# Encoder layer with three attention branches and a gated convolutional feed-forward

A Trainium2 kernel in Tile, and a series of changes to it. Each change is traced through the code, then its result is given.

The kernel normalises and modulates the tokens, runs twelve attention heads in three families, gates and merges the branches, projects the result, and ends with an up and a down projection computed by a seven-product block scheme. In the token projections each fp32 operand is split into a high and a low part, and TensorE sums three products of the parts in PSUM. The output projection runs in three rounds of token blocks: `proj_tokens` fills the banks, `normed` adds the result to `x1`, and `second_norm` turns each block into the left operands of the up projection. Tiles live in tagged pools with fixed slot counts, such as nine for `k4`, five for `e`, four for `w4` and three for `raw`. The framework derives the semaphores from tile accesses, and slots of a tag are handed out in the order of first writes in the code.

## The inputs

The reference program's inputs, by name, type and shape:

~~~text
x: float32 [1, 1024, 1024]
c: float32 [1, 1024]
w_ada: float32 [1, 1024, 6144]
b_ada: float32 [1, 6144]
norm_g: float32 [1, 4, 1024]
w_in: float32 [1, 1024, 5320]
b_gate: float32 [1, 3, 1024]
rel_table: float32 [1, 4, 257]
b_forget: float32 [1, 4]
w_branch: float32 [1, 3, 256, 1024]
w_out: float32 [1, 1024, 1024]
w_up: float32 [1, 1024, 5632]
conv_w: float32 [1, 3, 2816]
conv_b: float32 [1, 2816]
w_down: float32 [1, 2816, 1024]
~~~

## The kernel

This version passes the check below. Parts that the changes do not touch are left out, as marked.

~~~python
from contextlib import ExitStack
import concourse.bass as bass
import concourse.tile as tile
from concourse import mybir
from concourse._compat import with_exitstack
F32 = mybir.dt.float32
F32R = mybir.dt.float32r
BF = mybir.dt.bfloat16
I32 = mybir.dt.int32
AF = mybir.ActivationFunctionType
OP = mybir.AluOpType
PSUM = bass.MemoryType.PSUM
DRAM = bass.MemoryType.DRAM
P = 128
S = 1024
D = 1024
KD = D // P
NB = S // P
HALF = 512
DH = 64
NF = 2816 // P
N_IN = 5320
TOPK = 256
EPS = 1e-6
N_RAW, N_E, N_K4, N_B4, N_STK, N_PT, N_BI, N_P4 = 3, 5, 9, 7, 4, 2, 1, 12
AHEAD = 1
N_T2 = 3
N_FIRST = 2
UP_POS = 3
PRIO_S = 0
N_LATE = 2
D_AHEAD = 2
D_LOAD = 2
YG_POOL = (2, 2, 2, 2, 2, 2, 2, 1)
D_POOL = (2, 4, 5)
PRIO_N = 60
N_BANKS = {"d": 2, "s": 3, "n": 3}
N_EARLY = 12
RATE_IDX = 0.3
PRIO = 0
FPRIO = 30
PULLS = (1, 0.7, 0.7, 1.25, 1.25, 0, 0)
RATES = (0.45,) * 6
NEG = -1e30
C_QA, C_KA, C_VA = 0, 256, 512
C_QB, C_KB, C_VB, C_FB = 768, 1024, 1280, 1536
C_QC, C_KC, C_VC = 1540, 1796, 1860
C_QI, C_KI, C_WI, C_ZG = 1924, 2180, 2244, 2248
@with_exitstack
def encoder_layer(ctx: ExitStack, tc: tile.TileContext, x, w_ada, w_in, w_branch, w_out, w_up, w_down,
# ... lines 51 to 56 left out
    def dump(name, ap):
        if dbg and name in dbg:
            nc.sync.dma_start(dbg[name], ap)
    const = ctx.enter_context(tc.tile_pool(name="const", bufs=1))
    hp = ctx.enter_context(tc.tile_pool(name="hp", bufs=2))
    rawp = ctx.enter_context(tc.tile_pool(name="rawp", bufs=N_RAW))
    w4p = ctx.enter_context(tc.tile_pool(name="w4p", bufs=4))
    k4p = ctx.enter_context(tc.tile_pool(name="k4p", bufs=N_K4))
    small = ctx.enter_context(tc.tile_pool(name="small", bufs=4))
    psum = ctx.enter_context(tc.tile_pool(name="psum", bufs=2, space=PSUM))
    dram = ctx.enter_context(tc.tile_pool(name="dram", bufs=1, space=DRAM))
    x1_spill = dram.tile([S, D], F32, name="x1_spill")
    y_spill = dram.tile([3, 2, P, S], F32, name="y_spill")
    qc_spill = dram.tile([2, P, S], F32, name="qc_spill")
    M_spill = dram.tile([KD, P, 2, S], F32, name="M_spill")
    u_spill = dram.tile([NF, P, S], F32, name="u_spill")
    gate_spill = dram.tile([N_EARLY, P, S], F32, name="gate_spill")
    hh = hp.tile([P, KD, S], F32R, tag="h", name="hh")
    hl = hp.tile([P, KD, S], F32R, tag="h", name="hl")
    def raw4(name, shape=(P, 1024), dt=F32):
        return rawp.tile(list(shape), dt, tag="raw", name=name, bufs=N_RAW)
    def e4(name, shape=(P, 1024), dt=F32):
        return rawp.tile(list(shape), dt, tag="e", name=name, bufs=N_E)
    def k4(name, dt=F32, shape=(P, 1024)):
        return k4p.tile(list(shape), dt, tag="k4", name=name)
    def w4(name, shape):
        return w4p.tile(list(shape), F32R, tag="w4", name=name)
    def bank(tag, name):
        return psum.tile([P, HALF], F32, tag=tag, name=name, bufs=N_BANKS[tag])
    def sm(name, cols=1, dt=F32):
        return small.tile([P, cols], dt, tag=f"sm{cols}", name=name, bufs=40 if cols == 1 else 6)
    scp = ExitStack()
    sc_pool = scp.enter_context(tc.tile_pool(name="scores", bufs=1))
    bf_b = sc_pool.tile([P, 4], F32, name="bf_b")
    far = sc_pool.tile([P, 4], F32, name="far")
    boot = ExitStack()
    bootp = boot.enter_context(tc.tile_pool(name="boot", bufs=1))
    va = bootp.tile([112, P], F32, name="va")
    nc.sync.dma_start(va, vec_a)
    vc = bootp.tile([88, P], F32, name="vc")
    nc.sync.dma_start(vc, vec_c)
    dist = bootp.tile([P, P], I32, name="dist")
    pool.iota(dist, pattern=[[1, P]], base=0, channel_multiplier=-1)
    summ = bootp.tile([P, P], I32, name="summ")
    pool.iota(summ, pattern=[[1, P]], base=-(P - 1), channel_multiplier=1)
    ident = const.tile([P, P], F32, name="ident")
    dve.tensor_scalar(ident, dist, 0.0, None, op0=OP.is_equal)
    cmask = sc_pool.tile([P, 2 * P], F32, name="cmask")
# ... lines 105 to 107 left out
    ident_r = sc_pool.tile([P, P], F32R, name="ident_r")
    dve.tensor_scalar(ident_r, dist, 0.0, None, op0=OP.is_equal)
    future = sc_pool.tile([P, P], F32R, name="future")
    dve.tensor_scalar(future, dist, 0.0, NEG, op0=OP.is_gt, op1=OP.mult)
    ones = sc_pool.tile([P, P], F32, name="ones")
    dve.memset(ones, 1.0)
    one = const.tile([P, 1], F32, name="one")
    dve.memset(one, 1.0)
    mhalf = const.tile([P, 1], F32, name="mhalf")
    dve.memset(mhalf, -0.5)
    cols = const.tile([P, 112], F32, name="cols")
    ccol = const.tile([P, 88], F32, name="ccol")
# ... lines 120 to 128 left out
    gate_b = const.tile([P, 24], F32, name="gate_b")
    dve.tensor_scalar(gate_b, cols[:, 88:112], 0.5, None, op0=OP.mult)
    c_act = const.tile([P, KD], F32, name="c_act")
# ... lines 132 to 134 left out
    mod = const.tile([P, 48], F32, name="mod")
    mod_b1 = const.tile([P, 48], F32, name="mod_b1")
# ... lines 137 to 139 left out
    mod_g = const.tile([P, 48], F32, name="mod_g")
# ... lines 141 to 154 left out
    def ada_steps(per_k):
        acc = small.tile([P, 2, 2, P], F32, tag="ada_acc", name="ada_acc", bufs=1)
# ... lines 157 to 172 left out
    def ada_piece(srcs, per_k):
        for acc in ada_steps(per_k):
            pass
        ada_end(srcs, acc)
    def rstd_of(ss, name):
        v = sm(name)
        dve.tensor_scalar(v, ss, 1.0 / D, EPS, op0=OP.mult, op1=OP.add)
        r = sm(name + "r")
        pool.tensor_tensor(r, v, mhalf, op=OP.pow)
        return r
    def split(raw_ap, shape, name, eng=None, alloc=None):
        hi = (alloc or w4)(name + "h", shape)
        lo = (alloc or w4)(name + "l", shape)
        act.activation(hi, raw_ap, AF.Copy)
        (eng or dve).tensor_tensor(lo, raw_ap, hi.bitcast(F32), op=OP.subtract)
        return hi, lo
    def load_cols(w, c0, name, alloc=raw4, n=P):
        raw = alloc(name, (P, KD, P))
        nc.sync.dma_start(raw[:, :, 0:n], w[:, c0:c0 + n].rearrange("(k p) c -> p k c", p=P))
        return raw
    def mm_steps(o, wh, wl, hf):
        ts_ = slice(hf * HALF, (hf + 1) * HALF)
        for k in range(KD):
            if k:
                yield
            pe.matmul(o, wh[:, k], hh[:, k, ts_], start=(k == 0), stop=False)
            pe.matmul(o, wh[:, k], hl[:, k, ts_], start=False, stop=False)
            pe.matmul(o, wl[:, k], hh[:, k, ts_], start=False, stop=(k == KD - 1))
    def mm_feat(o, wh, wl, hf):
        for _ in mm_steps(o, wh, wl, hf):
            pass
    scores = {b: sc_pool.tile([P, P * (b + 1)], F32, name=f"sc{b}") for b in range(2, NB)}
    vC = sc_pool.tile([P, NB, DH], F32, name="vC")
    wi = sc_pool.tile([P, NB, 4], F32, name="wi")
    fb = sc_pool.tile([P, NB, 4], F32, name="fb")
    logf = sc_pool.tile([P, NB, 4], F32, name="logf")
    ab = sc_pool.tile([P, NB, 4], F32, name="ab")
# ... lines 210 to 212 left out
    b4p = p1.enter_context(tc.tile_pool(name="b4p", bufs=N_B4))
    def b4(name, shape=(P, 1024), dt=F32):
        return b4p.tile(list(shape), dt, tag="b4", name=name)
    def b4r(name, shape=(P, 1024)):
        return b4(name, shape, F32R)
    k4_any = lambda n, shape: k4(n, F32, shape)
# ... lines 219 to 238 left out
    def x_norm(t):
        ss = sm(f"ss{t}")
        act.activation(junk_a, xn[t], AF.Square, accum_out=ss)
        r = rstd_of(ss, f"r{t}")
        dve.tensor_scalar(xn[t], xn[t], r, None, op0=OP.mult)
    turned = {}
    def g0_turn(k, hf):
        pt = bank("n", f"xT{k}_{hf}")
        for t in range(4):
            pe.transpose(pt[:, t * P:(t + 1) * P], xn[hf * 4 + t][:, k * P:(k + 1) * P], ident)
        turned[k, hf] = pt
    def g0_hi(k, hf):
        if not hf:
            h32[k] = b4(f"h32_{k}")
        hs = slice(hf * HALF, (hf + 1) * HALF)
        act.activation(h32[k][:, hs], turned[k, hf], AF.Identity, bias=mod[:, k:k + 1], scale=mod[:, 8 + k:9 + k])
        act.activation(hh[:, k, hs], h32[k][:, hs], AF.Copy)
    def g0_lo(k, hf):
        hs = slice(hf * HALF, (hf + 1) * HALF)
        pool.tensor_tensor(hl[:, k, hs], h32[k][:, hs], hh[:, k, hs].bitcast(F32), op=OP.subtract)
# ... lines 259 to 268 left out
    def wqi(j):
        g0.append(split(raw_qi[j], (P, KD, P), f"wqi{j}"))
    E = mybir.EngineType
# ... lines 272 to 324 left out
    dump("hh", hh.bitcast(F32))
    def rope(halves, name, scale, alloc):
        z = alloc("z_" + name)
        zs = b4("zs_" + name)
        for hf in range(2):
            act.activation(z[:, hf * HALF:(hf + 1) * HALF], halves[hf], AF.Copy, scale=scale)
        for q in range(4):
            nc.sync.dma_start(zs[q * 32:q * 32 + 32], z[(q ^ 1) * 32:(q ^ 1) * 32 + 32])
        dve.tensor_tensor(z, z, cos, op=OP.mult)
        pool.tensor_tensor(zs, zs, sin, op=OP.mult)
        dve.tensor_tensor(z, z, zs, op=OP.add)
        return z
    def stack_q(alloc, z, off, name, eng=None):
        q = alloc(name)
        own, oth = slice(off, off + 64), slice(64 - off, 128 - off)
        act.activation(q[own], z[own], AF.Copy)
        (eng or dve).tensor_tensor(q[oth], z[own], q[own].bitcast(F32), op=OP.subtract)
        return q
    def stack_k(alloc, z, off, name, eng=None):
        k1 = stack_q(alloc, z, off, name + "1", eng)
        k2 = alloc(name + "2")
        nc.sync.dma_start(k2[0:64].bitcast(F32), k1[64:128].bitcast(F32))
        nc.sync.dma_start(k2[64:128].bitcast(F32), k1[0:64].bitcast(F32))
        return k1, k2
    def qk(o, q, ks, qb, k0, n, masked=False):
        qs = q[:, qb * P:(qb + 1) * P]
        pe.matmul(o[:, 0:n], qs, ks[0][:, k0:k0 + n], start=True, stop=False)
        if masked:
            pe.matmul(o[:, n - P:n], ident_r, future, start=False, stop=False)
        pe.matmul(o[:, 0:n], qs, ks[1][:, k0:k0 + n], start=False, stop=True)
    z_qi = [rope(g0_ps[m], f"qi{m}", 1.0, b4) for m in range(2)]
    z_kk = rope(g0_ps[2], "kk", 1.0, k4)
    dump("z_qi0", z_qi[0])
    dump("z_kk", z_kk)
# ... lines 359 to 371 left out
        dve.tensor_scalar(wi[:, gs], pv[:, :, 64:68], 0.0625, None, op0=OP.mult)
        dve.tensor_copy(fb[:, gs], pv[:, :, 68:72])
    def v_weights(c0, name, alloc):
        ws = []
        for g in range(2):
            raw = raw4(f"raw_{name}{g}", (P, 4, 256))
            nc.sync.dma_start(raw, w_in[g * 512:(g + 1) * 512, c0:c0 + 256].rearrange("(k p) c -> p k c", p=P))
            ws.append(split(raw, (P, 4, 256), f"{name}{g}", pool, alloc))
        return ws
    def v_tiles(name):
        return [k4(f"{name}{g}", F32, (P, 4, 256)) for g in range(2)]
    def v_steps(ws, v, t, name):
        o = bank("d", f"{name}ps{t}")
        tk = slice(t * P, (t + 1) * P)
        for k in range(KD):
            if k and k % 2 == 0:
                yield
            hi, lo = ws[k // 4]
            pe.matmul(o[:, 0:256], hh[:, k, tk], hi[:, k % 4], start=(k == 0), stop=False)
            pe.matmul(o[:, 0:256], hh[:, k, tk], lo[:, k % 4], start=False, stop=False)
            pe.matmul(o[:, 0:256], hl[:, k, tk], hi[:, k % 4], start=False, stop=(k == KD - 1))
        act.activation(v[t // 4][:, t % 4], o[:, 0:256], AF.Copy)
        yield
    def m_tile(c0, name, evac):
        def prep():
            return split(load_cols(w_in, c0, "raw_" + name), (P, KD, P), "w" + name, pool)
        def steps(w):
            for hf in range(2):
                o = bank("d", f"{name}_{hf}")
                yield from mm_steps(o, w[0], w[1], hf)
                evac(o, hf)
                yield
        return prep, steps
    def z_tile(c0, name, scale, into, key):
        def evac(o, hf):
            if not hf:
                into[key] = k4("z_" + name)
            act.activation(into[key][:, hf * HALF:(hf + 1) * HALF], o, AF.Copy, scale=scale)
        return m_tile(c0, name, evac)
    def run_all(items, marks):
        w = items[0][0]()
        for n, (_, steps) in enumerate(items):
            w_next = items[n + 1][0]() if n + 1 < len(items) else None
            yield from steps(w)
            w = w_next
            marks.append(n)
    z_A, z_B, vA, vB, qc_parts = {}, {}, [], [], []
    def values(c0, name, into):
        def prep():
            return v_weights(c0, name, w4)
        def steps(ws):
            into.extend(v_tiles(name))
            for t in range(NB):
                yield from v_steps(ws, into, t, name)
        return prep, steps
    def gate(b, m, done):
        tg = []
        def evac(o, hf):
            if not hf:
                tg.append(k4(f"tg{b}_{m}"))
            act.activation(tg[0][:, hf * HALF:(hf + 1) * HALF], o, AF.Tanh, scale=0.5,
                           bias=gate_b[:, b * 8 + m:b * 8 + m + 1])
            if hf:
                done(tg[0])
        return m_tile(C_ZG + b * D + m * P, f"g{b}_{m}", evac)
    early = [i for i in range(3 * KD) if (i + 1) * N_EARLY // (3 * KD) > i * N_EARLY // (3 * KD)]
    def early_gate(i):
        return gate(early[i] // KD, early[i] % KD, lambda tg: nc.sync.dma_start(gate_spill[i], tg))
    def qc_tile(j):
        prep, steps = m_tile(C_QC + j * P, f"qc{j}", lambda o, hf: qc_parts.append(o))
        def with_rope(w):
            yield from steps(w)
            nc.sync.dma_start(qc_spill[j], rope(qc_parts[-2:], f"qc{j}", DH ** -0.5, b4))
        return prep, with_rope
    def z_AB(z, cq, ck, j, n):
        return [z_tile(cq + j * P, f"q{n}{j}", 1.0, z, f"q{j}"),
                z_tile(ck + j * P, f"k{n}{j}", DH ** -0.5, z, f"k{j}")]
    items = [values(C_VA, "va", vA), qc_tile(0), qc_tile(1)] + z_AB(z_A, C_QA, C_KA, 0, "a")
    n_first = len(items)
    items += z_AB(z_A, C_QA, C_KA, 1, "a") + [values(C_VB, "vb", vB)] + z_AB(z_B, C_QB, C_KB, 0, "b")
    need_B0 = len(items)
    items += z_AB(z_B, C_QB, C_KB, 1, "b")
    need_B2 = len(items)
    items += [early_gate(i) for i in range(N_EARLY)]
    marks = []
    fill = {"steps": run_all(items, marks), "rate": 0.0, "due": 0.0}
    def tick(n_tiles):
        fill["due"] += n_tiles * fill["rate"]
        while fill["due"] >= 1.0:
            fill["due"] -= 1.0
            with tc.high_priority(-FPRIO):
                next(fill["steps"], None)
    def drain(n_items):
        while len(marks) < n_items and next(fill["steps"], 0) != 0:
            pass
    k_idx = stack_k(b4r, z_kk, 64, "ki")
    def idx_q(h):
        return stack_q(b4r, z_qi[h // 2], (h % 2) * 64, f"qi{h}")
    q_next = idx_q(0)
    fill["rate"] = RATE_IDX
    for h in range(4):
        q_idx = q_next
        for b in range(NB - 1, 1, -1):
            n = P * (b + 1)
            w_h = wi[:, b, h:h + 1]
            for c0 in range(0, n, HALF):
# ... lines 478 to 483 left out
                else:
                    rl = e4(f"rl{b}_{h}", (P, HALF))
                    act.activation(rl[:, 0:w], o[:, 0:w], AF.Relu)
                    dve.scalar_tensor_tensor(sc_, rl[:, 0:w], w_h, sc_, op0=OP.mult, op1=OP.add)
                tick(w // P)
            if b == 6 and h < 3:
                q_next = idx_q(h + 1)
    for b in range(2, NB):
# ... lines 492 to 501 left out
    TB = list(range(2, NB))
    on_act = {6, 4, 3}
    lim = sc_pool.tile([P, 6], F32, name="lim")
# ... lines 505 to 507 left out
    cnt = sc_pool.tile([P, 6], F32, name="cnt")
    hit = sc_pool.tile([P, 6], I32, name="hit")
    res = sc_pool.tile([P, 6], I32, name="res")
    thr = sc_pool.tile([P, 6], I32, name="thr")
# ... lines 512 to 519 left out
    def select_keys():
        sgn = sc_pool.tile([P, 6], F32, name="sgn")
# ... lines 522 to 537 left out
        below = sc_pool.tile([P, 6], F32, name="below")
        res_f = res.bitcast(F32)
        mag = sc_pool.tile([P, 6], F32, name="mag")
# ... lines 541 to 569 left out
    def pull(n=1.0):
        owed[0] += n
        while owed[0] >= 1.0:
            owed[0] -= 1.0
            next(background, None)
# ... lines 575 to 580 left out
    stk = p2.enter_context(tc.tile_pool(name="stk", bufs=N_STK))
    ptp = p2.enter_context(tc.tile_pool(name="ptp", bufs=N_PT))
    vhp = p2.enter_context(tc.tile_pool(name="vhp", bufs=1))
    bip = p2.enter_context(tc.tile_pool(name="bip", bufs=N_BI))
    def stk_t(n):
        return stk.tile([P, 1024], F32R, tag="stk", name=n)
    def bias_t(n):
        return bip.tile([P, 1024], F32, tag="bias", name=n)
# ... lines 589 to 592 left out
    cum = sc_pool.tile([P, NB, 4], F32, name="cum")
    tot = sc_pool.tile([P, NB, 4], F32, name="tot")
# ... lines 595 to 601 left out
    def soft(hd, g):
        q, ks, name = hd["q"], hd["ks"], hd["name"]
        blocks = (2 * g, 2 * g + 1)
        st = {}
        for i in blocks:
            j0 = hd["first"](i)
            n = P * (i + 1 - j0)
            e = e4(f"{name}e{i}")
            mx = None
            bias = hd["bias"](i, n)
            for c0 in range(0, n, HALF):
                w = min(HALF, n - c0)
                o = bank("s", f"{name}s{i}")
                qk(o, q, ks, i, j0 * P + c0, w, hd["causal"] and c0 + w == n)
                m2 = sm(f"{name}m{i}")
                dve.tensor_tensor_reduce(out=e[:, c0:c0 + w], in0=o[:, 0:w], in1=bias[:, c0:c0 + w], scale=-1.0,
                                         scalar=(3e38 if mx is None else mx), op0=OP.add, op1=OP.min,
                                         accum_out=m2)
                mx = m2
            st[i] = (e, j0, n, mx)
            tick(n // P)
        rs = {}
        for i in blocks:
            e, j0, n, mx = st[i]
            rs[i] = sm(f"{name}rs{i}")
            act.activation(e[:, 0:n], e[:, 0:n], AF.Exp, scale=-1.0, bias=mx, accum_out=rs[i])
        for i in blocks:
            e, j0, n, mx = st[i]
            ri = sm(f"{name}ri{i}")
            dve.reciprocal(ri, rs[i])
            pool.tensor_scalar(e[:, 0:n], e[:, 0:n], ri, 1.0, op0=OP.mult, op1=OP.mult)
        return {i: st[i][:2] for i in blocks}
    def weigh(hd, g, probs):
# ... lines 635 to 644 left out
        for a, pr in enumerate(pairs):
# ... lines 646 to 656 left out
            ph = ptp.tile([P, HALF], F32R, tag="ph", name=f"{name}ph{g}_{a}")
            pl = ptp.tile([P, HALF], F32R, tag="pl", name=f"{name}pl{g}_{a}")
# ... lines 659 to 669 left out
    def v_split(pieces, name):
        t = vhp.tile([P, NB, P], F32R, tag="vhl", name=name)
        for ap, b0 in pieces:
            nb = ap.shape[1]
            act.activation(t[:, b0:b0 + nb, 0:64], ap, AF.Copy)
            pool.tensor_tensor(t[:, b0:b0 + nb, 64:128], ap, t[:, b0:b0 + nb, 0:64].bitcast(F32), op=OP.subtract)
        return t
    def head_A(h):
# ... lines 678 to 692 left out
        return dict(name=f"A{h}", off=off, causal=False, first=lambda i: max(0, i - 4),
                    bias=lambda i, n: ba[:, 5 * P - n:5 * P],
                    q=stack_q(stk_t, z_A[f"q{h // 2}"], off, f"Aq{h}", pool),
                    ks=stack_k(stk_t, z_A[f"k{h // 2}"], off, f"Ak{h}", pool),
                    v=lambda: v_split([(vA[g][:, :, h * 64:h * 64 + 64], g * 4) for g in range(2)], f"Av{h}"))
    def head_B(h):
        nb_ = bias_t(f"nb{h}")
        for g in range(2):
            pb = bank("d", f"Bb{h}_{g}")
            for b in range(4):
                pe.transpose(pb[:, b * P:(b + 1) * P], cum[:, g * 4 + b, h:h + 1].to_broadcast([P, P]), ident)
            act.activation(nb_[:, g * HALF:(g + 1) * HALF], pb, AF.Copy, scale=-1.0)
        off = (h % 2) * 64
        return dict(name=f"B{h}", off=off, causal=True, first=lambda i: 0,
                    bias=lambda i, n: nb_[:, 0:n],
                    q=stack_q(stk_t, z_B[f"q{h // 2}"], off, f"Bq{h}", pool),
                    ks=stack_k(stk_t, z_B[f"k{h // 2}"], off, f"Bk{h}", pool),
                    v=lambda: v_split([(vB[g][:, :, h * 64:h * 64 + 64], g * 4) for g in range(2)], f"Bv{h}"))
    C = {}
    def head_C(h):
# ... lines 713 to 716 left out
        if h % 2 == 0:
            C["z"] = k4(f"z_qc{h // 2}")
            nc.sync.dma_start(C["z"], qc_spill[h // 2])
        off = (h % 2) * 64
        def values():
            if h == 0:
                C["v"] = v_split([(vC[:, :, :], 0)], "Cv")
            return C["v"]
        return dict(name=f"C{h}", off=off, causal=False, first=lambda i: 0,
                    bias=lambda i, n: (cmask[:, P:], cmask)[i] if i < 2 else scores[i],
                    q=stack_q(stk_t, C["z"], off, f"Cq{h}", pool), ks=C["ks"], v=values)
    heads = [(f, h) for f in (head_A, head_B, head_C) for h in range(4)]
    needs = {(head_A, 2): n_first + 2, (head_B, 0): need_B0, (head_B, 2): need_B2}
    pending = []
    def finish_one():
        hd, g, probs = pending.pop(0)
        with tc.high_priority(PRIO):
            weigh(hd, g, probs)
        if g == 3 and hd["off"]:
            nc.sync.dma_start(y_spill[hd["yi"][0], hd["yi"][1]], hd["y"])
    nxt = None
    y_cur = None
    for n_h, (f, h) in enumerate(heads):
        hd = nxt or f(h)
        if h % 2 == 0:
            y_cur = k4(f"y{n_h // 2}")
        fill["rate"] = RATES[n_h // 2]
        hd["y"], hd["yi"] = y_cur, (n_h // 4, (h // 2))
        hd["vhl"] = hd["v"]()
        for g in range(4):
            with tc.high_priority(PRIO):
                pending.append((hd, g, soft(hd, g)))
            if g == 3 and n_h + 1 < len(heads):
                drain(needs.get(heads[n_h + 1], 0))
                f2, h2 = heads[n_h + 1]
                if f2 is head_C and h2 == 0:
                    pull(99)
                nxt = f2(h2)
            while len(pending) > AHEAD:
                finish_one()
            pull(PULLS[1 + n_h // 2])
    while pending:
        finish_one()
    drain(len(items))
    for b in range(2, NB):
        dump(f"mb{b}", scores[b])
    def late_gate(b, m):
        got = []
        prep, steps = gate(b, m, got.append)
        for _ in steps(prep()):
            pass
        return got[0]
    late_ones = [(i // KD, i % KD) for i in range(3 * KD) if i not in early]
    tg_ahead = {bm: late_gate(*bm) for bm in late_ones[:N_LATE]}
    p2.close()
    scp.close()
    p3 = ExitStack()
    p4p = p3.enter_context(tc.tile_pool(name="p4p", bufs=N_P4))
    def p4(name, shape=(P, 1024), dt=F32):
        return p4p.tile(list(shape), dt, tag="p4", name=name)
    def p4r(name, shape=(P, 1024)):
        return p4(name, shape, F32R)
    ada_todo = [(a, a + 1) for v in (2, 3, 4) for a in range(v * 8, v * 8 + 8, 2)]
    ada_next = None
    M = [None] * KD
    for b in range(3):
        y_s = []
        for j in range(2):
            yt = k4(f"yb{b}_{j}")
            nc.sync.dma_start(yt, y_spill[b, j])
            y_s.append(split(yt, (P, S), f"y{b}_{j}", alloc=lambda n, sh: e4(n, sh, F32R)))
        for m in range(KD):
            wb = p4r(f"wb{b}_{m}", (P, 2, 2, P))
            rb = raw4(f"wbr{b}_{m}", (P, 2, P))
            nc.sync.dma_start(rb, w_branch[b][:, m * P:(m + 1) * P].rearrange("(k p) c -> p k c", p=P))
            act.activation(wb[:, 0], rb, AF.Copy)
            dve.tensor_tensor(wb[:, 1], rb, wb[:, 0].bitcast(F32), op=OP.subtract)
            if b * KD + m in early:
                tg = k4(f"tgb{b}_{m}")
                nc.sync.dma_start(tg, gate_spill[early.index(b * KD + m)])
            else:
                tg = tg_ahead.pop((b, m), None) or late_gate(b, m)
            if b == 0:
                M[m] = p4(f"M{m}")
            for hf in range(2):
                ts_ = slice(hf * HALF, (hf + 1) * HALF)
                oy = bank("s", f"yp{b}_{m}_{hf}")
# ... lines 804 to 812 left out
            if b == 2:
                mh = k4(f"Mh{m}", F32R)
                act.activation(mh, M[m], AF.Copy, scale=0.5)
                dve.scalar_tensor_tensor(M[m].bitcast(F32R), M[m], 0.5, mh.bitcast(F32), op0=OP.mult, op1=OP.subtract)
                nc.sync.dma_start(M_spill[m][:, 0], mh.bitcast(F32))
                nc.sync.dma_start(M_spill[m][:, 1], M[m])
            if b or m:
                if ada_next is not None:
                    ada_piece(*ada_next)
                ada_next = None
# ... lines 823 to 826 left out
    opp = ctx.enter_context(tc.tile_pool(name="opp", bufs=3))
    def t2(name, shape=(P, HALF)):
        return opp.tile(list(shape), F32, tag="t2", name=name, bufs=N_T2)
    def mod_row(v, halves, banks=None):
        for g in range(2):
            o = banks[g] if banks else bank("s", f"row{v}_{g}")
            for k in range(4):
                c = v * 8 + g * 4 + k
                pe.transpose(o[:, k * P:(k + 1) * P], mod[:, c:c + 1].to_broadcast([P, P]), ident)
            act.activation(halves[g], o, AF.Copy)
    def proj_tokens(n_k, operand, w, blocks, banks, name, stagger, engs):
        tags = iter(banks)
        o = [[bank(next(tags), f"{name}o{t}{e}") for e in range(2)] for t in range(len(blocks))]
        ts_ = slice(blocks[0] * P, (blocks[-1] + 1) * P)
        ops = []
        for k in range(n_k):
            raw = raw4(f"{name}raw{k}", (P, D))
            nc.sync.dma_start(raw, w[k * P:(k + 1) * P, :])
            wh, wl = split(raw, (P, D), f"{name}w{k}", engs[k % len(engs)])
            s = operand(k, ts_)
            ops.append((s, wh, wl))
            if k < n_k - stagger:
                steps = [(k, t) for t in range(len(blocks))]
            elif k < n_k - 1:
                continue
            else:
                steps = [(kk, t) for t in range(len(blocks)) for kk in range(n_k - stagger, n_k)]
            for kk, t in steps:
                s_, wh_, wl_ = ops[kk]
                tk = slice(t * P, (t + 1) * P)
                for e in range(2):
                    es = slice(e * HALF, (e + 1) * HALF)
                    pe.matmul(o[t][e], s_[:, 0, tk], wh_[:, es], start=(kk == 0), stop=False)
                    pe.matmul(o[t][e], s_[:, 0, tk], wl_[:, es], start=False, stop=False)
                    pe.matmul(o[t][e], s_[:, 1, tk], wh_[:, es], start=False, stop=(kk == n_k - 1))
        return o
    def normed(o, g_row, x1, tmp, name):
        ss2 = sm(name + "ss2", 2)
        for e in range(2):
            act.activation(tmp[:, e * HALF:(e + 1) * HALF], o[e], AF.Square, accum_out=ss2[:, e:e + 1])
        ss = sm(name + "ss")
        dve.tensor_tensor(ss, ss2[:, 0:1], ss2[:, 1:2], op=OP.add)
        r = rstd_of(ss, name)
        for e in range(2):
            es = slice(e * HALF, (e + 1) * HALF)
            dve.scalar_tensor_tensor(tmp[:, es], o[e], r, g_row[:, es], op0=OP.mult, op1=OP.mult)
        dve.tensor_tensor(x1, x1, tmp, op=OP.add)
    G1 = k4("G1")
    mod_row(2, (G1[:, 0:HALF], G1[:, HALF:]))
    big = [hp.tile([P, 2, 2, 4, 4, P], F32R, tag="h", name=f"big{j}") for j in range(2)]
    left = {"A11": big[0][:, 0], "A12": big[0][:, 1], "A22": big[1][:, 0], "S1": big[1][:, 1]}
    for n in ("S2", "S4", "S3"):
        left[n] = opp.tile([P, 2, 4, 4, P], F32R, tag="left", name=f"left_{n}")
    def put_left(name, src, i, eng):
        t = left[name]
        act.activation(t[:, 0, i], src, AF.Copy)
        eng.tensor_tensor(t[:, 1, i], src, t[:, 0, i].bitcast(F32), op=OP.subtract)
    h_even = [None]
    def second_norm(x1, xn2, tb):
        ss = sm(f"s2_{tb}")
        act.activation(xn2, x1, AF.Square, accum_out=ss)
        r = rstd_of(ss, f"n2_{tb}")
        dve.tensor_scalar(xn2, x1, r, None, op0=OP.mult)
        h32 = k4(f"h2_{tb}", F32, (P, KD, P))
        for g in range(2):
            pt = bank("n", f"xT2_{tb}_{g}")
            for kk in range(4):
                k = g * 4 + kk
                pe.transpose(pt[:, kk * P:(kk + 1) * P], xn2[:, k * P:(k + 1) * P], ident)
            for kk in range(4):
                k = g * 4 + kk
                if kk % 2:
                    act.activation(h32[:, k], pt[:, kk * P:(kk + 1) * P], AF.Identity,
                                   bias=mod[:, 24 + k:25 + k], scale=mod[:, 32 + k:33 + k])
                else:
                    dve.tensor_scalar(h32[:, k], pt[:, kk * P:(kk + 1) * P], mod[:, 32 + k:33 + k],
                                      mod[:, 24 + k:25 + k], op0=OP.mult, op1=OP.add)
        i = tb // 2
        lo, hi = h32[:, 0:4], h32[:, 4:8]
        if tb % 2 == 0:
            h_even[0] = h32
            put_left("A11", lo, i, dve)
            put_left("A12", hi, i, pool)
            return
        even = h_even[0]
        s = {n: t2(f"{n}_{i}", (P, 4, P)) for n in ("S1", "S2", "S3", "S4")}
        dve.tensor_tensor(s["S1"], lo, hi, op=OP.add)
        pool.tensor_tensor(s["S3"], even[:, 0:4], lo, op=OP.subtract)
        put_left("A22", hi, i, pool)
        dve.tensor_tensor(s["S2"], s["S1"], even[:, 0:4], op=OP.subtract)
        put_left("S1", s["S1"], i, dve)
        dve.tensor_tensor(s["S4"], even[:, 4:8], s["S2"], op=OP.subtract)
        put_left("S2", s["S2"], i, dve)
        put_left("S4", s["S4"], i, dve)
        put_left("S3", s["S3"], i, pool)
    w0, w1, w2, cb = (ccol[:, a * NF:(a + 1) * NF] for a in range(4))
    k4_first = lambda n, shape, dt: k4(n, dt, shape)
    w4_first = lambda n, shape, dt: w4(n, shape)
    R0 = dict(B11=e4, B21=e4, T1=e4, T2=w4_first, B22=w4_first, T3=k4_first, T4=raw4)
    def up_weights(f):
        wa = load_cols(w_up, f * P, f"ua{f}")
        wg = load_cols(w_up, NF * P + f * P, f"ug{f}")
        b11, b21, b12, b22 = wa[:, 0:4], wa[:, 4:8], wg[:, 0:4], wg[:, 4:8]
        ta = w4p.tile([P, 2, 4, P], F32, tag="w4", name=f"ta{f}")
        tb = w4p.tile([P, 2, 4, P], F32, tag="w4", name=f"tb{f}")
        T1, T2, T3, T4 = ta[:, 0], ta[:, 1], tb[:, 0], tb[:, 1]
        r = {}
        def put(name, src, eng):
            if f:
                t = k4(f"r{name}_{f}", F32R, (P, 2, 4, P))
            else:
                t = R0[name](f"r{name}_{f}", (P, 2, 4, P), F32R)
            act.activation(t[:, 0], src, AF.Copy)
            eng.tensor_tensor(t[:, 1], src, t[:, 0].bitcast(F32), op=OP.subtract)
            r[name] = t
        put("B11", b11, dve)
        pool.tensor_tensor(T1, b12, b11, op=OP.subtract)
        put("B21", b21, dve)
        pool.tensor_tensor(T2, b22, T1, op=OP.subtract)
        put("T1", T1, dve)
        put("T2", T2, dve)
        put("B22", b22, pool)
        pool.tensor_tensor(T3, b22, b12, op=OP.subtract)
        put("T3", T3, dve)
        pool.tensor_tensor(T4, b21, T2, op=OP.subtract)
        put("T4", T4, dve)
        return r
    def merged(k, ts_):
        n = ts_.stop - ts_.start
        s = e4(f"m{k}_{ts_.start}", (P, 2, HALF), F32R)
        nc.sync.dma_start(s[:, :, 0:n].bitcast(F32), M_spill[k][:, :, ts_])
        return s
    late = []
    for n_p, blocks in enumerate(((0, 1, 2), (3, 4, 5), (6, 7))):
        o3 = proj_tokens(KD, merged, w_out, blocks, "ddsssn", f"wo{n_p}", 2, (pool, dve))
        done = []
        for args in late[:3 if n_p < 2 else N_FIRST]:
            second_norm(*args)
        if UP_POS == n_p == 2:
            r_first = up_weights(0)
        for t, tb in enumerate(blocks):
            x1 = k4(f"x1_{tb}")
            nc.sync.dma_start(x1, x[tb * P:(tb + 1) * P, :])
            xn2 = k4(f"xn2_{tb}")
            normed(o3[t], G1, x1, xn2, f"n1_{tb}")
            nc.sync.dma_start(x1_spill[tb * P:(tb + 1) * P, :], x1)
            done.append((x1, xn2, tb))
        if n_p == 2:
            for args in late[N_FIRST:]:
                second_norm(*args)
        late = done
    if UP_POS == 3:
        r_first = up_weights(0)
    for args in late:
        with tc.high_priority(PRIO_S):
            second_norm(*args)
    def product(o, l, r, first, last, c0, c1):
        oc = o[:, c0:c1].rearrange("p (i c) -> p i c", c=P)
        for k in range(4):
            lh, ll = (left[l][:, j, c0 // P:c1 // P, k] for j in range(2))
            pe.matmul(oc, r[:, 0, k], lh, start=(first and k == 0), stop=False, skip_group_check=True)
            pe.matmul(oc, r[:, 0, k], ll, start=False, stop=False, skip_group_check=True)
            pe.matmul(oc, r[:, 1, k], lh, start=False, stop=(last and k == 3), skip_group_check=True)
    def up_tile(f, r, parts):
        X, Y, V = bank("d", f"X{f}"), bank("s", f"Y{f}"), bank("n", f"V{f}")
        a, g = e4(f"a{f}"), e4(f"g{f}")
        for n_part, (c0, c1) in enumerate(parts):
            def view(t, odd):
                t = t.rearrange("p (i two c) -> p i two c", two=2, c=P)
                return t[:, c0 // P:c1 // P, odd]
            def ps(o):
                return o[:, c0:c1].rearrange("p (i c) -> p i c", c=P)
            p1, p5, u2 = (t2(f"{n}_{f}_{c0}") for n in ("p1", "p5", "u2"))
            product(X, "A11", r["B11"], True, True, c0, c1)
            act.activation(p1[:, c0:c1], X[:, c0:c1], AF.Copy)
            if n_part == 0:
                yield
            product(Y, "A12", r["B21"], True, True, c0, c1)
            dve.tensor_tensor(view(a, 0), ps(Y), ps(p1), op=OP.add)
            product(V, "S1", r["T1"], True, True, c0, c1)
            act.activation(p5[:, c0:c1], V[:, c0:c1], AF.Copy)
            product(X, "S2", r["T2"], False, True, c0, c1)
            act.activation(u2[:, c0:c1], X[:, c0:c1], AF.Copy)
            product(V, "S4", r["B22"], False, True, c0, c1)
            dve.tensor_tensor(view(g, 0), ps(V), ps(u2), op=OP.add)
            product(X, "S3", r["T3"], False, True, c0, c1)
            dve.tensor_tensor(view(g, 1), ps(X), ps(p5), op=OP.add)
            if n_part == len(parts) - 1:
                yield
            product(X, "A22", r["T4"], False, True, c0, c1)
            act.activation(view(a, 1), ps(X), AF.Copy)
        cv = e4(f"cv{f}")
        act.activation(cv, a, AF.Identity, bias=cb[:, f:f + 1], scale=w2[:, f:f + 1])
        dve.scalar_tensor_tensor(cv[:, 1:], a[:, 0:S - 1], w1[:, f:f + 1], cv[:, 1:], op0=OP.mult, op1=OP.add)
        dve.scalar_tensor_tensor(cv[:, 2:], a[:, 0:S - 2], w0[:, f:f + 1], cv[:, 2:], op0=OP.mult, op1=OP.add)
        act.activation(cv, cv, AF.Gelu_apprx_tanh)
        pool.tensor_tensor(cv, cv, g, op=OP.mult)
        nc.sync.dma_start(u_spill[f], cv)
    r = r_first
    before = None
    for f in range(NF):
        tile_ = up_tile(f, r, [(0, 3 * P), (3 * P, HALF)] if f == 0 else [(0, HALF)])
        next(tile_)
        if before is not None:
            for _ in before:
                pass
        if f + 1 < NF:
            r = up_weights(f + 1)
        next(tile_)
        before = tile_
        if f in (2, 4, 6, 8):
            ada_piece((38 + f, 39 + f), ada_load((38 + f, 39 + f), raw4))
    for _ in before:
        pass
    ring = hp.tile([P, KD, S], F32R, tag="h", name="ring")
    acc = hp.tile([P, NB, S], F32, tag="h", name="acc")
    a2_ring, s12, s34 = (opp.tile([P, 4, S], F32, tag="left", name=n) for n in ("a2_ring", "s12", "s34"))
    XB = [bank(t, f"X_{i}") for i, t in enumerate("ddss")]
    VB = [bank(t, f"V_{i}") for i, t in enumerate("snnn")]
    n_left = 0
    def left_slot():
        nonlocal n_left
        n_left += 1
        return ring[:, n_left % KD].rearrange("p (a b) -> p a b", a=2)
    def side(t, odd):
        return t.rearrange("p (i two c) -> p i two c", two=2, c=P)[:, :, odd]
    def left_split(src, eng):
        t = left_slot()
        hi, lo = (t[:, j].rearrange("p (i c) -> p i c", c=P) for j in range(2))
        act.activation(hi, src, AF.Copy)
        eng.tensor_tensor(lo, src, hi.bitcast(F32), op=OP.subtract)
        return t
    def right_split(src, eng, name, alloc=None):
        t = alloc(name, (P, 2, HALF)) if alloc else k4(name, F32R, (P, 2, HALF))
        act.activation(t[:, 0], src, AF.Copy)
        eng.tensor_tensor(t[:, 1], src, t[:, 0].bitcast(F32), op=OP.subtract)
        return t
    ORDER = (("A11", "B11"), ("A12", "B21"), ("S1", "T1"), ("S2", "T2"), ("S4", "B22"), ("S3", "T3"), ("A22", "T4"))
    def down_load(f, alloc_u, alloc_w):
        u = alloc_u(f"u{f}")
        nc.sync.dma_start(u, u_spill[f])
        w = alloc_w(f"wd{f}")
        nc.sync.dma_start(w, w_down[f * P:(f + 1) * P, :])
        return u, w
    w4_raw = lambda n: w4p.tile([P, S], F32, tag="w4", name=n)
    loaded = {}
    def chunk_load(c):
        for k in range(2):
            loaded[c, 0, k] = down_load(4 * c + k, e4 if c else (lambda n: a2_ring[:, k]), raw4)
        for k in range(2):
            loaded[c, 1, k] = down_load(4 * c + 2 + k, lambda n: a2_ring[:, (2 * c + 2 + k) % 4], w4_raw)
# ... lines 1078 to 1083 left out
        def total(k, t, j, name, a, b, op):
            o = t[:, j]
            if name[0] == "S":
                o = o.rearrange("p (i c) -> p i c", c=P)
            (pool if c else dve).tensor_tensor(o, src[k][a], src[k][b], op=op)
            src[k][name] = o
# ... lines 1090 to 1110 left out
    N_C = 5
    def view2(t):
        return t.rearrange("p (a b) -> p a b", a=2)
    def all_prepared():
        for c in range(N_C):
            yield from prepared(c)
    C = {n: [acc[:, 2 * i + o, e * HALF:(e + 1) * HALF] for i in range(4)]
         for n, o, e in (("C11", 0, 0), ("C12", 0, 1), ("C21", 1, 0), ("C22", 1, 1))}
    PLAN = ((XB, True, "C11"), (VB, True, "C11"), (VB, True, "C22"), (XB, False, "C12"), (VB, False, "C12"),
            (XB, False, "C22"), (XB, False, "C21"))
    fin = []
    def final_operands():
        for j, (u, w) in enumerate(last_in):
            fin.append(([left_split(side(u, 0), dve)],
                        [right_split(w[:, e * HALF:(e + 1) * HALF], dve, f"wl{j}_{e}",
                                     None if j else w4) for e in range(2)]))
        for j, (u, w) in enumerate(last_in):
            fin[j][0].append(left_split(side(u, 1), dve))
    def final_block(tb, banks):
        xr = (e4 if tb % 3 else raw4)(f"xf{tb}")
        nc.sync.dma_start(xr, x1_spill[tb * P:(tb + 1) * P, :])
# ... lines 1132 to 1192 left out
def rope_tables():
    import numpy as np
    f32 = np.float32
    inv = np.power(f32(10000.0), -np.arange(0, DH, 2, dtype=f32) / f32(DH)).astype(f32)
    ang = (np.arange(S, dtype=f32)[:, None] * inv[None, :]).astype(f32)
    c, s = np.cos(ang).astype(f32).T, np.sin(ang).astype(f32).T
    return np.concatenate([c, c, c, c]).copy(), np.concatenate([-s, s, -s, s]).copy()
# ... lines 1200 to 1212 left out
def kernel(**inputs):
# ... lines 1214 to 1218 left out
    for name, a in host_arrays(inputs).items():
        arrays[f"in_{name}"] = np.ascontiguousarray(a)
        args[name] = nc.dram_tensor(f"in_{name}", a.shape, mybir.dt.from_np(a.dtype), kind="ExternalInput").ap()
    args["out"] = nc.dram_tensor("out_0", (S, D), F32, kind="ExternalOutput").ap()
# ... lines 1223 to 1227 left out
~~~

## The check

Each version is built for the chip and then run in the instruction-level simulator with its race detector on. The run must end, and the outputs must be finite and agree with the reference within bounds. A version can fail by a data race (a PSUM bank conflict among them), a semaphore race, a deadlock, NaN or inf, wrong values, a read of memory that it has not written, or a refusal by the build. The simulator fills memory that was never written with NaN and refuses most reads of bytes that still belong to an earlier tile. Tile gives a tile its slot at its first write; tiles of one tag take their slots in the order in which the code first writes them, while other ready work may be reordered; a deadlock over slots is found when the kernel is built.

## Change 1, to the kernel above

~~~diff
--- before.py
+++ after.py
@@ -25,8 +25,6 @@
 N_RAW, N_E, N_K4, N_B4, N_STK, N_PT, N_BI, N_P4 = 3, 5, 9, 7, 4, 2, 1, 12
 AHEAD = 1
 N_T2 = 3
-N_FIRST = 2
-UP_POS = 3
 PRIO_S = 0
 N_LATE = 2
 D_AHEAD = 2
@@ -920,9 +918,8 @@
         put_left("S4", s["S4"], i, dve)
         put_left("S3", s["S3"], i, pool)
     w0, w1, w2, cb = (ccol[:, a * NF:(a + 1) * NF] for a in range(4))
-    k4_first = lambda n, shape, dt: k4(n, dt, shape)
     w4_first = lambda n, shape, dt: w4(n, shape)
-    R0 = dict(B11=e4, B21=e4, T1=e4, T2=w4_first, B22=w4_first, T3=k4_first, T4=raw4)
+    R0 = dict(B11=e4, B21=e4, T1=e4, T2=w4_first, B22=w4_first, T3=e4, T4=e4)
     def up_weights(f):
         wa = load_cols(w_up, f * P, f"ua{f}")
         wg = load_cols(w_up, NF * P + f * P, f"ug{f}")
@@ -960,10 +957,9 @@
     for n_p, blocks in enumerate(((0, 1, 2), (3, 4, 5), (6, 7))):
         o3 = proj_tokens(KD, merged, w_out, blocks, "ddsssn", f"wo{n_p}", 2, (pool, dve))
         done = []
-        for args in late[:3 if n_p < 2 else N_FIRST]:
-            second_norm(*args)
-        if UP_POS == n_p == 2:
-            r_first = up_weights(0)
+        if n_p < 2:
+            for args in late:
+                second_norm(*args)
         for t, tb in enumerate(blocks):
             x1 = k4(f"x1_{tb}")
             nc.sync.dma_start(x1, x[tb * P:(tb + 1) * P, :])
@@ -972,11 +968,10 @@
             nc.sync.dma_start(x1_spill[tb * P:(tb + 1) * P, :], x1)
             done.append((x1, xn2, tb))
         if n_p == 2:
-            for args in late[N_FIRST:]:
+            for args in late:
                 second_norm(*args)
         late = done
-    if UP_POS == 3:
-        r_first = up_weights(0)
+    r_first = up_weights(0)
     for args in late:
         with tc.high_priority(PRIO_S):
             second_norm(*args)
~~~

The change allocates `T3` and `T4` of the first up tile from `e4`, runs the pending `second_norm` calls of the last `proj_tokens` round after its `normed` calls, and fixes `up_weights(0)` after the loop. Two things are to be checked: whether `a0` and `g0` can get `e` slots while the `R0` tiles are live, and whether nine `k4` slots cover `late` plus the new `x1` and `xn2`.

`R0` sends `B11`, `B21`, `T1`, `T3` and `T4` to the `e` tag, and `N_E` is 5. Both parts of `up_tile(0, ...)` read all five, and the second part rewrites `X`, `Y` and `V` only after the first has evacuated them into `a` and `g`. `a` would be a sixth `e` tile, which is a fault. Its first write, however, follows `product(Y, "A12", ...)` over columns 0 to 384, which needs block 4 from `second_norm`. The `k4` fault comes before that.

When the last round's `normed` starts, `k4` holds `G1`, `h2_2` for block 3, and `x1_3` to `x1_5` with `xn2_3` to `xn2_5`: eight. `x1_6` is the ninth, `xn2_6` the tenth.

`G1` and `x1_6` wait for `normed` of block 6. The other seven wait for `second_norm`, coded after it. Its first instruction writes an `ss` in the one-column tag of `sm`, behind the `ss` of block 6, which needs the `Square` into `xn2_6`. The circle is closed over nine held slots.

Verdict: it deadlocks.

Result: the version deadlocked.

~~~text
DeadlockException: Deadlock detected!
Tile xn2_6_8834 (needed by I-8836, InstActivation from kernel.py::864) is waiting for a slot of tag 'k4' of pool 'k4p' (bufs=9); all of that tag's slots are held by G1_8022, h2_2_8597, x1_3_8620, x1_4_8636, x1_5_8652, x1_6_8832, xn2_3_8622, xn2_4_8638, xn2_5_8654.
Tile ug2_9341 (needed by I-9342, InstDMACopy from kernel.py::189) is waiting for a slot of tag 'raw' of pool 'rawp' (bufs=3); all of that tag's slots are held by ua1_9108, ua2_9339, ug1_9110.
If the tiles on a line above must be live at the same time, raise bufs= for their tag or give some of them another tag.
  line 1218, in kernel: with tile.TileContext(nc) as tc:
~~~

## Change 2, to the kernel above

~~~diff
--- before.py
+++ after.py
@@ -25,8 +25,6 @@
 N_RAW, N_E, N_K4, N_B4, N_STK, N_PT, N_BI, N_P4 = 3, 5, 9, 7, 4, 2, 1, 12
 AHEAD = 1
 N_T2 = 3
-N_FIRST = 2
-UP_POS = 3
 PRIO_S = 0
 N_LATE = 2
 D_AHEAD = 2
@@ -922,7 +920,7 @@
     w0, w1, w2, cb = (ccol[:, a * NF:(a + 1) * NF] for a in range(4))
     k4_first = lambda n, shape, dt: k4(n, dt, shape)
     w4_first = lambda n, shape, dt: w4(n, shape)
-    R0 = dict(B11=e4, B21=e4, T1=e4, T2=w4_first, B22=w4_first, T3=k4_first, T4=raw4)
+    R0 = dict(B11=e4, B21=e4, T1=e4, T2=w4_first, B22=w4_first, T3=k4_first, T4=k4_first)
     def up_weights(f):
         wa = load_cols(w_up, f * P, f"ua{f}")
         wg = load_cols(w_up, NF * P + f * P, f"ug{f}")
@@ -959,24 +957,19 @@
     late = []
     for n_p, blocks in enumerate(((0, 1, 2), (3, 4, 5), (6, 7))):
         o3 = proj_tokens(KD, merged, w_out, blocks, "ddsssn", f"wo{n_p}", 2, (pool, dve))
-        done = []
-        for args in late[:3 if n_p < 2 else N_FIRST]:
+        for args in late:
             second_norm(*args)
-        if UP_POS == n_p == 2:
+        late = []
+        if n_p == 2:
             r_first = up_weights(0)
         for t, tb in enumerate(blocks):
             x1 = k4(f"x1_{tb}")
             nc.sync.dma_start(x1, x[tb * P:(tb + 1) * P, :])
             xn2 = k4(f"xn2_{tb}")
-            normed(o3[t], G1, x1, xn2, f"n1_{tb}")
+            with tc.high_priority(PRIO_N if n_p == 2 else 0):
+                normed(o3[t], G1, x1, xn2, f"n1_{tb}")
             nc.sync.dma_start(x1_spill[tb * P:(tb + 1) * P, :], x1)
-            done.append((x1, xn2, tb))
-        if n_p == 2:
-            for args in late[N_FIRST:]:
-                second_norm(*args)
-        late = done
-    if UP_POS == 3:
-        r_first = up_weights(0)
+            late.append((x1, xn2, tb))
     for args in late:
         with tc.high_priority(PRIO_S):
             second_norm(*args)
~~~

The change moves `T4` to `k4_first`, runs every pending `second_norm` before `normed`, calls `up_weights(0)` ahead of the last round's `normed`, and raises that `normed`'s priority. Two things are to be checked: whether the `k4` tag can hold `T3` and `T4` from that earlier point through `up_weights(1)`, and whether `up_weights(0)` can get its `raw`, `w4` and `e` slots behind `proj_tokens`.

In the last round `second_norm` on blocks 3 to 5 is coded first. `k4` then holds `G1`, `h2_2` and six block tiles, so `h2_3` is the ninth. Block 3 gives back `h2_2`, `h2_3`, `x1_3` and `xn2_3`, and after blocks 4 and 5 only `G1` remains. `T3` and `T4` make three, `x1_6` to `xn2_7` seven, `h2_6` and `h2_7` at most nine. `G1` ends with `normed` of block 7 and the block tiles end with `second_norm`. `T3`, `T4` and the seven tiles of `up_weights(1)` are then exactly nine.

The last `proj_tokens` uses banks `d`, `d`, `s`, `s`, which the second round's `normed` has emptied. Its matmuls need nothing of `up_weights(0)`, so they return all `raw`, `w4` and `e` slots. `up_weights(0)` takes two of three `raw`, four of four `w4` (`ta`, `tb`, `T2`, `B22`) and three of five `e`, which leaves two for `a` and `g`. The `ta` and `tb` slots come free after the `put` of `T4`, so the next pair fits. The raised priority reorders ready work only.

Verdict: it passes the check.

Result: the version passed the check.

## Change 3, to the kernel above

~~~diff
--- before.py
+++ after.py
@@ -25,7 +25,7 @@
 N_RAW, N_E, N_K4, N_B4, N_STK, N_PT, N_BI, N_P4 = 3, 5, 9, 7, 4, 2, 1, 12
 AHEAD = 1
 N_T2 = 3
-N_FIRST = 2
+N_FIRST = 1
 UP_POS = 3
 PRIO_S = 0
 N_LATE = 2
@@ -971,12 +971,10 @@
             normed(o3[t], G1, x1, xn2, f"n1_{tb}")
             nc.sync.dma_start(x1_spill[tb * P:(tb + 1) * P, :], x1)
             done.append((x1, xn2, tb))
-        if n_p == 2:
-            for args in late[N_FIRST:]:
-                second_norm(*args)
+        for args in late:
+            second_norm(*args)
         late = done
-    if UP_POS == 3:
-        r_first = up_weights(0)
+    r_first = up_weights(0)
     for args in late:
         with tc.high_priority(PRIO_S):
             second_norm(*args)
~~~

The change sets `N_FIRST` to 1, adds a `second_norm` loop over all of `late` after `normed` in every round while keeping the earlier loop, and makes `up_weights(0)` unconditional. Two things are to be checked: whether repeated `second_norm` calls on the same `args` leave `h_even` and the left operands right, and whether the `k4` tag can serve every `x1`, `xn2` and `h2` tile in write order.

`second_norm` reads `x1` unchanged and overwrites `xn2` from it, so a second call writes the same values. The repeated calls run 0, 1, 2: block 1 again reads block 0, and `h_even[0]` ends on the new `h2_2`. Block 3 reads that one in both of its calls. The left operands would be right.

Because of the repetition, `x1_0` to `x1_2` and `xn2_0` to `xn2_2` stay live past the second round's `normed`. With `G1` they are seven. The first `h2_2` has no reader left after its `put_left` calls, and `x1_3` and `xn2_3` fill slots eight and nine. `x1_4` is the tenth tile.

The six old tiles leave only after the repeated `second_norm`. Its first instruction writes an `ss` in the one-column tag of `sm`, behind the `ss` of `normed` for block 4. That needs `xn2_4`, which follows `x1_4` in `k4`. `G1` waits for the same `normed`, and block 3's pair for the third round. The circle is closed. The third round would lack a slot for `xn2_6` too, but `x1_4` is served earlier.

Verdict: it deadlocks.

Result: the version deadlocked.

~~~text
DeadlockException: Deadlock detected!
Tile wo2o10_8774 (needed by I-8790, InstMatmult from kernel.py::859) is waiting for a slot of tag 's' of pool 'psum' (bufs=3); all of that tag's slots are held by wo1o10_8304, wo1o11_8305, wo1o20_8306.
Tile wo2w2h_8818 (needed by I-8820, InstActivation from kernel.py::186) is waiting for a slot of tag 'w4' of pool 'w4p' (bufs=4); all of that tag's slots are held by wo2w0h_8778, wo2w0l_8779, wo2w1h_8798, wo2w1l_8799.
Tile wo2raw5_8876 (needed by I-8877, InstDMACopy from kernel.py::844) is waiting for a slot of tag 'raw' of pool 'rawp' (bufs=3); all of that tag's slots are held by wo2raw2_8816, wo2raw3_8836, wo2raw4_8856.
[cut]
~~~

## Change 4, to the kernel above

~~~diff
--- before.py
+++ after.py
@@ -25,7 +25,7 @@
 N_RAW, N_E, N_K4, N_B4, N_STK, N_PT, N_BI, N_P4 = 3, 5, 9, 7, 4, 2, 1, 12
 AHEAD = 1
 N_T2 = 3
-N_FIRST = 2
+N_FIRST = 1
 UP_POS = 3
 PRIO_S = 0
 N_LATE = 2
@@ -972,11 +972,10 @@
             nc.sync.dma_start(x1_spill[tb * P:(tb + 1) * P, :], x1)
             done.append((x1, xn2, tb))
         if n_p == 2:
-            for args in late[N_FIRST:]:
+            for args in late:
                 second_norm(*args)
         late = done
-    if UP_POS == 3:
-        r_first = up_weights(0)
+    r_first = up_weights(0)
     for args in late:
         with tc.high_priority(PRIO_S):
             second_norm(*args)
~~~

The change sets `N_FIRST` to 1, makes the last round's second loop run `second_norm` over all of `late`, and calls `up_weights(0)` unconditionally. Two things are to be checked: whether calling `second_norm` on block 3 both before and after `normed` leaves its left operands right, and whether `k4` has slots for `x1_6` to `xn2_7` given how long block 3's tiles and `h2_2` stay live.

`late[:3 if n_p < 2 else N_FIRST]` now gives block 3 in the last round, and the loop after `normed` gives blocks 3, 4 and 5. `second_norm` recomputes `xn2` from an unchanged `x1`, and an odd block leaves `h_even[0]` alone. Block 3 therefore reads `h2_2` twice and writes equal operands twice. That place holds in its values.

The second call also keeps `x1_3`, `xn2_3` and `h2_2` live. With `G1` and the two tiles each of blocks 4 and 5 they are eight. The first call's `h2_3` is ninth and is returned, then `x1_6` takes that slot. `xn2_6`, first written by the `Square` in `normed`, is the tenth.

Seven holders are released only by the later `second_norm` calls. The first of them writes an `ss` in the one-column tag of `sm`, which comes behind the `ss` of `normed` for block 6, and that depends on the `Square` into `xn2_6`. `G1` and `x1_6` are read further on in the same `normed`. Every one of the nine slots waits for `xn2_6`: deadlock.

Verdict: it deadlocks.

Result: the version deadlocked.

~~~text
DeadlockException: Deadlock detected!
Tile ua2_9383 (needed by I-9384, InstDMACopy from kernel.py::191) is waiting for a slot of tag 'raw' of pool 'rawp' (bufs=3); all of that tag's slots are held by rT4_0_9054, ua1_9152, ug1_9154.
Tile xn2_6_8878 (needed by I-8880, InstActivation from kernel.py::866) is waiting for a slot of tag 'k4' of pool 'k4p' (bufs=9); all of that tag's slots are held by G1_8022, h2_2_8597, x1_3_8620, x1_4_8636, x1_5_8652, x1_6_8876, xn2_3_8622, xn2_4_8638, xn2_5_8654.
Tile tb1_9157 (needed by I-9175, InstTensorTensor from kernel.py::949) is waiting for a slot of tag 'w4' of pool 'w4p' (bufs=4); all of that tag's slots are held by rB22_0_9046, rT2_0_9043, ta1_9156, tb0_9031.
If the tiles on a line above must be live at the same time, raise bufs= for their tag or give some of them another tag.
[cut]
~~~

## Change 5, to the kernel above

~~~diff
--- before.py
+++ after.py
@@ -25,7 +25,7 @@
 N_RAW, N_E, N_K4, N_B4, N_STK, N_PT, N_BI, N_P4 = 3, 5, 9, 7, 4, 2, 1, 12
 AHEAD = 1
 N_T2 = 3
-N_FIRST = 2
+N_FIRST = 1
 UP_POS = 3
 PRIO_S = 0
 N_LATE = 2
@@ -960,10 +960,9 @@
     for n_p, blocks in enumerate(((0, 1, 2), (3, 4, 5), (6, 7))):
         o3 = proj_tokens(KD, merged, w_out, blocks, "ddsssn", f"wo{n_p}", 2, (pool, dve))
         done = []
-        for args in late[:3 if n_p < 2 else N_FIRST]:
-            second_norm(*args)
-        if UP_POS == n_p == 2:
-            r_first = up_weights(0)
+        if n_p < 2:
+            for args in late:
+                second_norm(*args)
         for t, tb in enumerate(blocks):
             x1 = k4(f"x1_{tb}")
             nc.sync.dma_start(x1, x[tb * P:(tb + 1) * P, :])
~~~

The change sets `N_FIRST` to 1 and restricts the `second_norm` loop before `normed` to the first two rounds, leaving the later `late[N_FIRST:]` loop as it is. Two things are to be checked: whether the `k4` slots suffice for the last round's `x1`, `xn2` and `h2` tiles, and whether every block passes through `second_norm` so that all parts of `left` are written before `product` reads them.

In the last round only `for args in late[N_FIRST:]` is left, and with `N_FIRST` at 1 it covers blocks 4 and 5. `x1_3` and `xn2_3` then have no reader after `normed` and the DMA to `x1_spill`, and `h2_2` none after its `put_left` calls. At `x1_6` the live `k4` tiles are `G1` and four of blocks 4 and 5. The four tiles of blocks 6 and 7 make nine. `G1` ends with `normed` of block 7, so `h2_4` gets a slot, and the slots suffice.

`late = done` then drops block 3. It is the odd block with `i = tb // 2` equal to 1, the only writer of index 1 of `A22`, `S1`, `S2`, `S3` and `S4`. In the first part of `up_tile(0, ...)`, `product(V, "S1", r["T1"], True, True, c0, c1)` reads indices 0 to 2. `left["S1"]` is `big[1][:, 1]`, in the two-slot `h` tag that `hh` and `hl` used. Index 1 still carries an earlier tile's bytes, and the read is refused. A chip would multiply stale values.

Verdict: it reads memory that it has not written, or goes out of bounds.

Result: the version read memory that it had not written, or went out of bounds.

~~~text
RuntimeError: Attempt to read data for sbuf tensor big1_8036 (id: 1201) accessed memory that's potentially conflicting with
  - hh_84 (line 74, id: 6)
~~~

## Change 6, on top of change 2

~~~diff
--- before.py
+++ after.py
@@ -25,6 +25,8 @@
 N_RAW, N_E, N_K4, N_B4, N_STK, N_PT, N_BI, N_P4 = 3, 5, 9, 7, 4, 2, 1, 12
 AHEAD = 1
 N_T2 = 3
+N_FIRST = 1
+UP_POS = 3
 PRIO_S = 0
 N_LATE = 2
 D_AHEAD = 2
@@ -957,19 +959,18 @@
     late = []
     for n_p, blocks in enumerate(((0, 1, 2), (3, 4, 5), (6, 7))):
         o3 = proj_tokens(KD, merged, w_out, blocks, "ddsssn", f"wo{n_p}", 2, (pool, dve))
-        for args in late:
-            second_norm(*args)
-        late = []
-        if n_p == 2:
-            r_first = up_weights(0)
+        done = []
         for t, tb in enumerate(blocks):
             x1 = k4(f"x1_{tb}")
             nc.sync.dma_start(x1, x[tb * P:(tb + 1) * P, :])
             xn2 = k4(f"xn2_{tb}")
-            with tc.high_priority(PRIO_N if n_p == 2 else 0):
-                normed(o3[t], G1, x1, xn2, f"n1_{tb}")
+            normed(o3[t], G1, x1, xn2, f"n1_{tb}")
             nc.sync.dma_start(x1_spill[tb * P:(tb + 1) * P, :], x1)
-            late.append((x1, xn2, tb))
+            done.append((x1, xn2, tb))
+        for args in late:
+            second_norm(*args)
+        late = done
+    r_first = up_weights(0)
     for args in late:
         with tc.high_priority(PRIO_S):
             second_norm(*args)
~~~

The change moves the `second_norm` loop after `normed` in every round, drops the raised priority of the last `normed`, and moves `up_weights(0)` behind the loop. Two things are to be checked: whether `T3` and `T4` get `k4` slots at the new place of `up_weights(0)`, and whether `k4` can hold two rounds' `x1` and `xn2` tiles together with `G1` and `h_even`.

`up_weights(0)` now stands after the loop, where blocks 6 and 7 would hold four `k4` tiles. `T3` and `T4` would make six, `h2_6` and `h2_7` at most eight, and later the seven tiles of `up_weights(1)` nine with `T3` and `T4`. That place would hold if the code reached it.

In the version it starts from, `second_norm` came before the new `x1` tiles. Now the second round begins its `normed` calls with `G1`, `x1_0` to `x1_2` and `xn2_0` to `xn2_2` all live: seven, and no `h2` tile exists yet. `x1_3` and `xn2_3` are the eighth and ninth. `x1_4` has no slot.

The six old tiles end in `second_norm`, whose first instruction writes an `ss` in the one-column tag of `sm`. The `ss` of `normed` for block 4 precedes it there and needs the `Square` into `xn2_4`, which follows `x1_4` in `k4`. `G1` waits for that `normed`, and `x1_3` and `xn2_3` for the third round. Nine holders and one waiter form a closed circle.

Verdict: it deadlocks.

Result: the version deadlocked.

~~~text
DeadlockException: Deadlock detected!
Tile x1_4_8532 (needed by I-8533, InstDMACopy from kernel.py::965) is waiting for a slot of tag 'k4' of pool 'k4p' (bufs=9); all of that tag's slots are held by G1_8022, x1_0_8254, x1_1_8270, x1_2_8286, x1_3_8516, xn2_0_8256, xn2_1_8272, xn2_2_8288, xn2_3_8518.
Tile wo2o10_8670 (needed by I-8686, InstMatmult from kernel.py::859) is waiting for a slot of tag 's' of pool 'psum' (bufs=3); all of that tag's slots are held by wo1o10_8304, wo1o11_8305, wo1o20_8306.
Tile wo2w2h_8714 (needed by I-8716, InstActivation from kernel.py::186) is waiting for a slot of tag 'w4' of pool 'w4p' (bufs=4); all of that tag's slots are held by wo2w0h_8674, wo2w0l_8675, wo2w1h_8694, wo2w1l_8695.
[cut]
~~~
